# A change to a kernel

A Trainium2 kernel in raw Bass. Each change is traced through the code before it is run; then its result is given, and at the end why.

## The inputs

From the reference program:

~~~python
D_MODEL = 1024
BATCH = 1
SEQ = 128
DEPTH = 1
DEC_BATCH = 1
DEC_SEQ = 128
PAST_LEN = 128
GRID_W = 64
EPS = 1e-6
SSM_WIDTH = D_MODEL // 2
SSM_GROUP = 16
SSM_GROUPS = SSM_WIDTH // SSM_GROUP
SSM_STATE = 64
MLA_HEADS = 8
QK_NOPE = 64
QK_ROPE = 32
V_DIM = 64
Q_RANK = 384
KV_RANK = 256
MLA_WIDTH = MLA_HEADS * V_DIM
MIX_WIDTH = SSM_WIDTH + MLA_WIDTH
IN_WIDTH = SSM_WIDTH + Q_RANK + KV_RANK + QK_ROPE
IN_SPLITS = (SSM_WIDTH, SSM_WIDTH + Q_RANK, SSM_WIDTH + Q_RANK + KV_RANK)
ROPE_BASE = 10000.0
Q_BLOCK = 128
N_KEYS = 128
N_EXPERTS = N_KEYS * N_KEYS
PEER_HEADS = 8
PEER_TOPK = 16
KEY_DIM = 128
TOKEN_BLOCK = 128
kernel_name = "hymba_s5_mla_peer_prefix_dit"
F32 = jnp.float32
~~~

The reference program's inputs, by name, type and shape:

~~~text
x_prompt: float32 [1, 128, 1024]
x_sample: float32 [1, 128, 1024]
c: float32 [1, 1024]
cache_ckv: float32 [1, 1, 128, 256]
cache_krope: float32 [1, 1, 128, 32]
state_ssm: float32 [1, 1, 2, 2, 32, 64]
c_ctx: float32 [1024]
w_mod: float32 [1, 1024, 6144]
b_mod: float32 [1, 6144]
norm1: float32 [1, 1024]
w_in: float32 [1, 1024, 1184]
ssm_lam_re: float32 [1, 2, 32, 64]
ssm_lam_im: float32 [1, 2, 32, 64]
ssm_log_dt: float32 [1, 2, 32]
ssm_b_re: float32 [1, 2, 32, 64, 16]
ssm_b_im: float32 [1, 2, 32, 64, 16]
ssm_c_re: float32 [1, 2, 32, 16, 64]
ssm_c_im: float32 [1, 2, 32, 16, 64]
ssm_d: float32 [1, 512]
w_glu: float32 [1, 512, 512]
q_norm: float32 [1, 384]
w_uq: float32 [1, 384, 768]
kv_norm: float32 [1, 256]
w_uk: float32 [1, 256, 512]
w_uv: float32 [1, 256, 512]
w_out: float32 [1, 1024, 1024]
norm2: float32 [1, 1024]
w_query: float32 [1, 1024, 2048]
sub_keys: float32 [1, 8, 2, 128, 128]
u_table: float32 [1, 16384, 1024]
v_table: float32 [1, 16384, 1024]
final_norm: float32 [1024]
~~~

## The kernel

This version passes the check below. Parts that the changes do not touch are left out, as marked.

~~~python
import math
from contextlib import ExitStack
import numpy as np
import concourse.bass as bass
from concourse import mybir
F32 = mybir.dt.float32
U32 = mybir.dt.uint32
ALU = mybir.AluOpType
ACT = mybir.ActivationFunctionType
AX = mybir.AxisListType
P = 128
G = 2
D = 1024
KD = D // P
EPS = 1e-6
SSM = 512
SG, SN, SP_ = 32, 64, 16
TILES = SG * SN // P
NC = SSM // P
QR, KVR, ROPE, NOPE, VD = 384, 256, 32, 64, 64
HEADS = 8
QK = NOPE + ROPE
SCALE = QK ** -0.5
PH, TOPK, NKEYS = 8, 16, 128
HI = PH * 2
PICKS = PH * TOPK
BATCH = 8
NB = PICKS // BATCH
UNITS = 8
UP = PICKS * G // UNITS
WSLOT = KD * 512
NSLOT = 4
MAGIC = 12582912.0
# ... lines 34 to 36 left out
LOW = -3.0e38
LOADS = ([f"mod{n}" for n in range(4)] + ["in_u", "in_q", "in_kv"] + [f"mod{n}" for n in range(4, 12)]
         + ["uq", "glu", "ukv", "out0", "out1"] + [f"query{n}" for n in range(4)])
def bank_plan():
    order = [(f"mod{n}", 6 + n % 2) for n in range(4)]
# ... lines 42 to 51 left out
    order += [(f"q_{g}_{q}", 2 * g + q) for g in range(G) for q in range(2)]
    order += [("glu0", 4), ("glu1", 5)]
    nxt = [6]
    def ring(name):
        order.append((name, nxt[0] % 8))
        nxt[0] += 1
    for b in range(3):
        ring(f"k{b}")
    for b in range(3):
        ring(f"v{b}")
    for g in range(G):
        for q in range(2):
            ring(f"qT_{g}_{q}")
    for b in range(3):
        for q in range(2):
            ring(f"kT_{b}_{q}")
    for g in range(G):
        for q in range(2 + 2 * g):
            ring(f"s_{g}_{q}")
    for q in range(2):
        ring(f"pT_0_{q}")
    ring("at0")
    for h in range(2):
        ring(f"mix_0_{h}")
    for q in range(4):
        ring(f"pT_1_{q}")
    ring("at1")
    for h in range(2):
        ring(f"mix_1_{h}")
    for q in range(2):
        ring(f"h2T_0_{q}")
    ring("qry_0_0")
    ring("sc_0_0")
    for q in range(2):
        ring(f"h2T_1_{q}")
    ring("qry_1_0")
    ring("sc_1_0")
    for n in range(1, 3):
        for g in range(G):
            ring(f"qry_{g}_{n}")
        for g in range(G):
            ring(f"sc_{g}_{n}")
    order += [(f"acc_0_{h}", h) for h in range(2)]
    order += [(f"{v}_{g}_3", b + g) for v, b in (("qry", 4), ("sc", 6)) for g in range(G)]
    order += [(f"acc_1_{h}", 2 + h) for h in range(2)]
    plan, uses = {}, [0] * 8
    for name, bank in order:
        uses[bank] += 1
        plan[name] = (bank, uses[bank])
    return plan
VEC = {"sh1": 0, "sc1": 1, "g1": 2, "sh2": 3, "sc2": 4, "g2": 5}
def layer(nc, x_prompt, x_sample, c_cols, w_mod, b_mod, norm1, w_in, lam, bmat, cmat, ssm_d, h0,
# ... lines 104 to 107 left out
    with ExitStack() as ctx:
        def sb(name, shape, dt=F32):
            return ctx.enter_context(nc.sbuf_tensor(name, shape, dt))
        def sem(name):
            return ctx.enter_context(nc.semaphore(name))
        ring = sb("ring", [P, NSLOT, WSLOT])
# ... lines 114 to 118 left out
        modrow = sb("modrow", [P, 3, 512])
# ... lines 120 to 127 left out
        ident = sb("ident", [P, P])
# ... lines 129 to 135 left out
        psum = ctx.enter_context(nc.psum_tensor("psum", [P, 8, 512], F32))
        at = [0]
        def part(n):
            at[0] += n
            return small[:, at[0] - n:at[0]]
# ... lines 141 to 145 left out
        DT = 2 * TILES
# ... lines 147 to 184 left out
        def take(n):
            o[0] += n
            return arena[:, o[0] - n:o[0]]
# ... lines 188 to 195 left out
        g1b = arena[:, 0:2048].rearrange("p (g n) -> p g n", g=G)
        n2b = arena[:, 2048:3072]
        tmpB = arena[:, 3072:4096]
        sc2b = arena[:, 19712:21760].rearrange("p (g n) -> p g n", g=G)
        sh2b = arena[:, 21760:23808].rearrange("p (g n) -> p g n", g=G)
# ... lines 201 to 224 left out
        g2b = arena[:, 5120:7168].rearrange("p (g n) -> p g n", g=G)
# ... lines 226 to 234 left out
        modrow_ready = sem("modrow_ready")
# ... lines 236 to 242 left out
        prod_ready, v_ready, g_ready, qd_ready, qp_ready, q_used = (
            sem(n) for n in ("prod_ready", "v_ready", "g_ready", "qd_ready", "qp_ready", "q_used"))
        last_ready = sem("last_ready")
        y_ready, yg_ready, ssm_ready = sem("y_ready"), sem("yg_ready"), sem("ssm_ready")
        q_ready, k_ready, nb_ready, probs_ready = (
            sem(n) for n in ("q_ready", "k_ready", "nb_ready", "probs_ready"))
        h2_ready, sq2_ready, rstd2_ready = sem("h2_ready"), sem("sq2_ready"), sem("rstd2_ready")
        n1_in, n2_in, fn_in = sem("n1_in"), sem("n2_in"), sem("fn_in")
        rows_in = {v: sem(f"{v}_in") for v in ("g1", "sc2", "sh2", "g2")}
        best_ready, gexp_ready, idx_ready = (
            sem(n) for n in ("best_ready", "gexp_ready", "idx_ready"))
        scores_ready = sem("scores_ready")
        staged, stepped = sem("staged"), sem("stepped")
        u_landed = [sem(f"u{k}_landed") for k in range(BATCH)]
        v_landed = [sem(f"v{k}_landed") for k in range(BATCH)]
# ... lines 258 to 261 left out
        block = ctx.enter_context(nc.Block())
        def bank(name, *cut):
            return psum[:, plan[name][0], :]
        def wait_filled(eng, name):
            b, n = plan[name]
            eng.wait_ge(filled[b], n)
        def wait_emptied(eng, name):
            b, n = plan[name]
            eng.wait_ge(emptied[b], n)
        def empties(ins, name):
            ins.then_inc(emptied[plan[name][0]], 1)
        def slot_of(name):
            n = LOADS.index(name)
            return n % NSLOT, 16 * (n // NSLOT + 1)
        def weight(name, cols, k=KD):
            return ring[:, slot_of(name)[0], 0:k * cols].rearrange("p (k n) -> p k n", k=k)
        SRC = {f"mod{n}": (w_mod[:, 512 * n:512 * n + 512].rearrange("(k p) n -> p k n", p=P), KD, 512)
# ... lines 279 to 289 left out
        LAST = {f"mod{n}": f"mod{n}" for n in range(12)}
        LAST |= {"in_u": "u1", "in_q": "cq1", "in_kv": "kv", "glu": "glu1", "uq": "q_1_1", "ukv": "v2",
                 "out0": "mix_1_0", "out1": "mix_1_1"}
        LAST |= {f"query{n}": f"qry_1_{n}" for n in range(4)}
        @block.sync
        def _(sp):
            def spread_rows(v, out):
                for g in range(G):
                    for half in range(2):
                        n = 2 * VEC[v] + half
                        row = 32 * (n % 4) + g
                        sp.dma_start(out[:, g, 512 * half:512 * half + 512],
                                     modrow[row:row + 1, n // 4, :].unsqueeze(1).to_broadcast([1, P, 512])).then_inc(rows_in[v], 16)
            def load(n):
                name = LOADS[n]
                src, k, cols = SRC[name]
                if n >= NSLOT:
                    wait_filled(sp, LAST[LOADS[n - NSLOT]])
                sp.dma_start(weight(name, cols, k), src).then_inc(landed[n % NSLOT], 16)
            sp.dma_start(ccol[:, :, :], c_cols).then_inc(c_in, 16)
            sp.dma_start(lam_sb, lam).then_inc(s5_in, 16)
            sp.dma_start(iota[:, :], iota_in).then_inc(s5_in, 16)
            load(0)
            sp.dma_start(ident[:, :], ident_in).then_inc(cst_in, 16)
            sp.wait_ge(pool_step, 1)
            for j in range(4):
                sp.dma_start(brow[32 * j:32 * j + G, :, :],
                             b_mod.rearrange("(k j) n -> j k n", j=4)[j:j + 1].to_broadcast([G, 3, 512])).then_inc(cst_in, 16)
            for n in range(1, 4):
                load(n)
            sp.dma_start(x[:, 0, :], x_prompt).then_inc(x_in, 16)
            sp.dma_start(x[:, 1, :], x_sample).then_inc(x_in, 16)
            sp.dma_start(n1b, norm1.to_broadcast([P, D])).then_inc(n1_in, 16)
            sp.dma_start(h0_sb, h0).then_inc(b_in, 16)
            sp.dma_start(bm, bmat).then_inc(b_in, 16)
# ... lines 325 to 329 left out
            for n in range(5, len(LOADS)):
                if LOADS[n] == "mod7":
                    sp.wait_ge(latent_ready, 2)
                load(n)
                if LOADS[n] == "in_kv":
                    sp.dma_start(qnb, q_norm.to_broadcast([P, QR])).then_inc(norm_in, 16)
                    sp.dma_start(kvb, kv_norm.to_broadcast([P, KVR])).then_inc(norm_in, 16)
                if LOADS[n] == "mod6":
                    wait_filled(sp, "kv")
                    sp.dma_start(ckvn[:, 1, :], cache_ckv).then_inc(cache_in, 16)
                if LOADS[n] == "out0":
                    sp.wait_ge(modrow_ready, 2)
                    sp.wait_ge(last_ready, 2 * TILES + 1)
                    spread_rows("sc2", sc2b)
                    spread_rows("sh2", sh2b)
                    sp.wait_ge(ssm_ready, 2)
                    sp.dma_start(n2b, norm2.to_broadcast([P, D])).then_inc(n2_in, 16)
                    spread_rows("g1", g1b)
                if LOADS[n] == "query1":
                    wait_filled(sp, "at1")
                    sp.dma_start(keys_sb, keys).then_inc(keys_in, 16)
            sp.wait_ge(h2_ready, 2)
            sp.dma_start(fnb, final_norm.to_broadcast([P, D])).then_inc(fn_in, 16)
            for g in range(G):
                wait_filled(sp, f"sc_{g}_3")
            spread_rows("g2", g2b)
            for g, y in enumerate((y_prompt, y_sample)):
                sp.wait_ge(y_out_ready, g + 1)
                sp.dma_start(y, h[:, g, :]).then_inc(stored, 16)
            sp.wait_ge(stored, 5 * 16)
        @block.tensor
        def _(pe):
            def start(name):
                b, n = plan[name]
                if n > 1:
                    pe.wait_ge(emptied[b], n - 1)
                return psum[:, b, :]
            def finish(ins, name):
                ins.then_inc(filled[plan[name][0]], 1)
            def arrived(name):
                s, n = slot_of(name)
                pe.wait_ge(landed[s], n)
            def mod_chunk(n):
                arrived(f"mod{n}")
                out, w, j = start(f"mod{n}"), weight(f"mod{n}", 512), 32 * (n % 4)
                for k in range(KD):
                    mm = pe.matmul(out[j:j + G, :], scol[:, k, :], w[:, k, :], start=k == 0, stop=k == KD - 1,
                                   tile_position=(0, j))
                finish(mm, f"mod{n}")
            def mod_pair(n):
                outs = []
                for m in (n, n + 1):
                    arrived(f"mod{m}")
                    outs.append((start(f"mod{m}"), weight(f"mod{m}", 512), 32 * (m % 4)))
                for k in range(KD):
                    for i, (out, w, j) in enumerate(outs):
                        mm = pe.matmul(out[j:j + G, :], scol[:, k, :], w[:, k, :], start=k == 0, stop=k == KD - 1,
                                       tile_position=(0, j))
                        if k == KD - 1:
                            finish(mm, f"mod{n + i}")
            def broadcast(v, g):
                for half in range(2):
                    n = 2 * VEC[v] + half
                    name, j = f"bc_{v}_{g}_{half}", 32 * (n % 4)
                    out = start(name)
                    mm = pe.matmul(out, ident[:, j + g:j + g + 1].to_broadcast([P, P]), modrow[:, n // 4, :], start=True, stop=True)
                    finish(mm, name)
            def transposes(name, sources, rows=P):
                out = start(name)
                for i, src in enumerate(sources):
                    mm = pe.transpose(out[0:rows, P * i:P * i + P], src, ident[:, :])
                finish(mm, name)
            pe.wait_ge(silu_ready, 1)
            for n in range(4):
                mod_chunk(n)
            pe.wait_ge(cst_in, 80)
            pe.wait_ge(modrow_ready, 1)
            for g in range(G):
                broadcast("sc1", g)
# ... lines 409 to 416 left out
            def tokens(ap, d):
                ap = ap.rearrange("p (g t) -> p g t", g=G)
                return ap[:, :, ::-1] if d else ap
            def s5_in_mm(tp, d):
                if tp:
                    pe.wait_ge(bu_used, 2 * (tp - 1) + d + 1)
                pe.wait_ge(pad_ready, 2 * (2 * tp + d + 1))
                for i in range(2):
                    tile = 2 * tp + i
                    for r in range(2):
                        mm = pe.matmul(psum[:, 2 * d + i, 256 * r:256 * r + 256],
                                       pads[tile % 4][:, r, :], tokens(uT[:, tile // 4, :], d), start=True, stop=True)
                mm.then_inc(bu_ready, 1)
            def s5_in(tp):
                for d in range(2):
                    s5_in_mm(tp, d)
# ... lines 433 to 452 left out
            def query_latent(g):
                arrived("in_q")
                arrived("in_kv")
                out = start(f"cq{g}")
                for k in range(KD):
                    mm = pe.matmul(out[:, 0:QR], hT[:, k, P * g:P * g + P], wq[:, k, :], start=k == 0, stop=k == KD - 1)
                for k in range(KD):
                    mm = pe.matmul(out[:, QR:QR + ROPE], hT[:, k, P * g:P * g + P], wkv[:, k, KVR:KVR + ROPE],
                                   start=k == 0, stop=k == KD - 1)
                finish(mm, f"cq{g}")
            def key_latents():
                out = start("kv")
                for g in range(G):
                    for k in range(KD):
                        mm = pe.matmul(out[:, KVR * g:KVR * g + KVR], hT[:, k, P * g:P * g + P], wkv[:, k, 0:KVR],
                                       start=k == 0, stop=k == KD - 1)
                finish(mm, "kv")
# ... lines 470 to 484 left out
            def s5_out(tp):
                for d in range(2):
                    s5_out_mm(tp, d)
            def attention_queries(g, q):
                arrived("uq")
                w, out = weight("uq", HEADS * QK, 3), start(f"q_{g}_{q}")
                for k in range(3):
                    mm = pe.matmul(out[:, 0:384], cqT[:, g, k, :], w[:, k, 384 * q:384 * q + 384],
                                   start=k == 0, stop=k == 2)
                finish(mm, f"q_{g}_{q}")
# ... lines 495 to 504 left out
            for tp in range(2, TILES // 2):
# ... lines 506 to 511 left out
                if tp == 7:
# ... lines 513 to 515 left out
                    for g in range(G):
                        wait_emptied(pe, f"cqT{g}")
                    pe.wait_ge(bu_used, TILES)
                    for q in range(2):
                        attention_queries(0, q)
# ... lines 521 to 524 left out
                if tp % 4 == 3:
                    pe.wait_ge(q_used, 2 * tp + 3)
                    pe.sem_inc(filled[4 + tp // 4], 1)
            pe.wait_ge(last_ready, 2 * TILES + 1)
            finish(pe.transpose(start("hlast")[0:2 * DT, 0:P], hlast, ident[:, :]), "hlast")
            for q in range(2):
# ... lines 531 to 545 left out
            for m, name in enumerate("kv"):
                for b in range(3):
                    out = start(f"{name}{b}")
                    for k in range(2):
                        mm = pe.matmul(out, ckvT[b][:, k, :], w[:, 2 * m + k, :], start=k == 0, stop=k == 1)
                    finish(mm, f"{name}{b}")
            for g in range(G):
                pe.wait_ge(q_ready, g + 1)
                for q in range(2):
                    transposes(f"qT_{g}_{q}", [qtok[:, g, a, :] for a in range(4 * q, 4 * q + 4)], QK)
            pe.wait_ge(k_ready, 3)
            for b in range(3):
                wait_emptied(pe, f"k{b}")
                for q in range(2):
                    transposes(f"kT_{b}_{q}", [ktok[:, b, a, :] for a in range(4 * q, 4 * q + 4)], QK)
            for b in range(3):
                for q in range(2):
                    wait_emptied(pe, f"kT_{b}_{q}")
            for g in range(G):
                per, nb_, b0 = (4, 1, 0) if g == 0 else (2, 2, 1)
                wait_emptied(pe, f"qT_{g}_0")
                wait_emptied(pe, f"qT_{g}_1")
                for q in range(2 + 2 * g):
                    out = start(f"s_{g}_{q}")
                    for a in range(per):
                        mm = pe.matmul(out[:, nb_ * P * a:nb_ * P * (a + 1)], qT[0:QK, g, per * q + a, :],
                                       kT[0:QK, per * q + a, b0:b0 + nb_, :], start=True, stop=True)
                    finish(mm, f"s_{g}_{q}")
            for b in range(3):
                wait_emptied(pe, f"v{b}")
            def attended(g):
                pe.wait_ge(probs_ready, g + 1)
                for q in range(2 + 2 * g):
                    transposes(f"pT_{g}_{q}", [probs[:, P * i:P * i + P] for i in range(4 * q, 4 * q + 4)])
                for q in range(2 + 2 * g):
                    wait_emptied(pe, f"pT_{g}_{q}")
                out = start(f"at{g}")
                for pair in range(HEADS // 2):
                    for b in range(1 + g):
                        for r in (0, VD):
                            a = 2 * pair + r // VD
                            mm = pe.matmul(out[r:r + VD, P * pair:P * pair + P],
                                           vtok[:, g + b, VD * a:VD * a + VD], prT[:, (1 + g) * a + b, :],
                                           start=b == 0, stop=b == g, tile_position=(0, r))
                finish(mm, f"at{g}")
            def out_projection(g):
                pe.wait_ge(ssm_ready, 2)
                for half in range(2):
                    arrived(f"out{half}")
                    w, out = weight(f"out{half}", 512), start(f"mix_{g}_{half}")
                    for k in range(KD):
                        if k == 4:
                            wait_emptied(pe, f"at{g}")
                        mm = pe.matmul(out, mixT[:, k, P * g:P * g + P], w[:, k, :], start=k == 0, stop=k == KD - 1)
                    finish(mm, f"mix_{g}_{half}")
            def h2_transposed(g):
                pe.wait_ge(h2_ready, g + 1)
                for q in range(2):
                    transposes(f"h2T_{g}_{q}", [h[:, g, P * k:P * k + P] for k in range(4 * q, 4 * q + 4)])
                for q in range(2):
                    wait_emptied(pe, f"h2T_{g}_{q}")
            def queries(g, n):
                arrived(f"query{n}")
                w, out = weight(f"query{n}", 512), start(f"qry_{g}_{n}")
                for i in range(4):
                    for k in range(KD):
                        mm = pe.matmul(out[:, P * i:P * i + P], w[:, k, P * i:P * i + P], hT[:, k, P * g:P * g + P],
                                       start=k == 0, stop=k == KD - 1)
                finish(mm, f"qry_{g}_{n}")
            def scores(g, n):
                wait_emptied(pe, f"qry_{g}_{n}")
                out = start(f"sc_{g}_{n}")
                for i in range(4):
                    mm = pe.matmul(out[:, P * i:P * i + P], qryT[:, (2 * n + g) % 4, i, :], keys_sb[:, 4 * n + i, :],
                                   start=True, stop=True)
                finish(mm, f"sc_{g}_{n}")
            def accumulate(g, it, first=False, last=False):
                if first:
                    for half in range(2):
                        start(f"acc_{g}_{half}")
                for k in range(BATCH):
                    pe.wait_ge(diag_ready, BATCH * it + (k + 2))
                    pe.wait_ge(v_landed[k], 16 * (it + 1))
                    for half in range(2):
                        mm = pe.matmul(bank(f"acc_{g}_{half}"), diag[:, k, :], v_rows[k][:, 512 * half:512 * half + 512],
                                       start=first and k == 0, stop=last and k == BATCH - 1)
                        if last and k == BATCH - 1:
                            finish(mm, f"acc_{g}_{half}")
                    if not (last and k == BATCH - 1):
                        mm.then_inc(v_free, 1)
            attended(0)
            out_projection(0)
            attended(1)
            out_projection(1)
            h2_transposed(0)
            queries(0, 0)
            pe.wait_ge(keys_in, 16)
            scores(0, 0)
            h2_transposed(1)
            queries(1, 0)
            scores(1, 0)
            wait_filled(pe, "qry_1_0")
            pe.sem_inc(v_free, BATCH // 2)
            for n in range(1, 4):
                for g in range(G):
                    queries(g, n)
                for g in range(G):
                    scores(g, n)
                if n == 1:
                    wait_filled(pe, "qry_1_1")
                    pe.sem_inc(v_free, BATCH // 2)
                if n == 2:
                    accumulate(0, 0, first=True)
            for g in range(G):
                if g:
                    accumulate(g, NB, first=True)
                with pe.Fori(NB * g + 1, NB * g + NB - 1) as it:
                    accumulate(g, it)
                accumulate(g, NB * g + NB - 1, last=True)
                if g == 0:
                    wait_filled(pe, "acc_0_1")
                    pe.sem_inc(v_free, 1)
        @block.scalar
        def _(act):
            n = [0]
            def step(ins):
                n[0] += 1
                ins.then_inc(act_step, 1)
                act.wait_ge(act_step, n[0])
            def evacuate(dst, src, name, last=True):
                wait_filled(act, name)
                ins = act.copy(dst, src)
                if last:
                    empties(ins, name)
# ... lines 680 to 685 left out
            def mod_evac(m):
                j = 32 * (m % 4)
                evacuate(modrow[j:j + G, m // 4, :], bank(f"mod{m}")[j:j + G, :], f"mod{m}")
# ... lines 689 to 697 left out
            def soft_exp(u):
                act.wait_ge(best_ready, u + 1)
                cut = gate[:, bass.ds(UP * u, UP)]
                act.activation(cut, cut, ACT.Exp).then_inc(gexp_ready, 1)
            for g in range(G):
                for q in range(2):
                    evacuate(hT[:, 4 * q:4 * q + 4, P * g:P * g + P], bank(f"hT_{g}_{q}").rearrange("p (k n) -> p k n", k=4),
                             f"hT_{g}_{q}")
            def input_evac(i):
                evacuate(uT[:, 2 * i:2 * i + 2, :], bank(f"u{i}"), f"u{i}")
            def square(src, width, col, count):
                act.activation(junk5[:, 0:width], src, ACT.Square, accum_out=ms_a[:, col:col + 1]).then_inc(sq_ready, 1)
                act.wait_ge(sq_ready, count)
            def fill_pads(tp, d):
                if d:
                    act.wait_ge(bu_ready, 2 * tp + 1)
                elif tp >= 2:
                    act.wait_ge(bu_ready, 2 * (tp - 1))
                for i in range(2):
                    tile = 2 * tp + i
                    j = tile % 4
                    act.copy(pads[j][32 * j:32 * j + 32, :, :],
                             fbT[32 * j:32 * j + 32, d * 4 + tile // 4:16:8, :]).then_inc(pad_ready, 1)
# ... lines 721 to 766 left out
            for i in range(2):
                wait_filled(act, f"glu{i}")
                empties(act.activation(sgT[:, 2 * i:2 * i + 2, :], bank(f"glu{i}"), ACT.Sigmoid), f"glu{i}")
            for b in range(3):
                evacuate(ktok[:, b, :, 0:NOPE], bank(f"k{b}").rearrange("p (a d) -> p a d", a=HEADS), f"k{b}")
            for b in range(3):
                evacuate(vtok[:, b, :], bank(f"v{b}"), f"v{b}")
            for b in range(3):
                for q in range(2):
                    evacuate(kT[0:QK, 4 * q:4 * q + 4, b, :],
                             bank(f"kT_{b}_{q}")[0:QK, :].rearrange("p (a n) -> p a n", a=4), f"kT_{b}_{q}")
            for g in range(G):
                per, nb_ = (4, 1) if g == 0 else (2, 2)
                act.wait_ge(nb_ready, g + 1)
                if g:
                    wait_filled(act, "pT_0_1")
                for a in range(HEADS):
                    w = nb_ * P
                    ins = act.activation(probs[:, w * a:w * a + w],
                                         bank(f"s_{g}_{a // per}")[:, w * (a % per):w * (a % per) + w], ACT.Exp,
                                         bias=nb[:, a:a + 1], scale=SCALE, accum_out=rs[:, a:a + 1])
                    if a % per == per - 1:
                        empties(ins, f"s_{g}_{a // per}")
                    else:
                        step(ins)
                for q in range(2 + 2 * g):
                    evacuate(prT[:, 4 * q:4 * q + 4, :], bank(f"pT_{g}_{q}").rearrange("p (a n) -> p a n", a=4),
                             f"pT_{g}_{q}")
                act.wait_ge(stored, 3 * 16)
                evacuate(mixT[:, 4:8, P * g:P * g + P], bank(f"at{g}").rearrange("p (a n) -> p a n", a=4), f"at{g}")
            def turned(g):
                for q in range(2):
                    evacuate(hT[:, 4 * q:4 * q + 4, P * g:P * g + P],
                             bank(f"h2T_{g}_{q}").rearrange("p (k n) -> p k n", k=4), f"h2T_{g}_{q}")
            def scored(g, n):
                cut = s_sb[:, 2048 * g + 512 * n:2048 * g + 512 * n + 512]
                evacuate(cut, bank(f"sc_{g}_{n}"), f"sc_{g}_{n}")
                wait_emptied(act, f"sc_{g}_{n}")
                act.sem_inc(scores_ready, 1)
            def query(g, n):
                if n >= 2:
                    wait_filled(act, f"sc_{g}_{n - 2}")
                evacuate(qryT[:, (2 * n + g) % 4, :, :], bank(f"qry_{g}_{n}").rearrange("p (i n) -> p i n", i=4), f"qry_{g}_{n}")
            act.sem_inc(gel_ready, 1)
            act.sem_inc(diag_ready, 1)
            def weigh(it):
                act.wait_ge(u_free, BATCH * (it + 2))
                act.activation(gel[:, 0:BATCH], dots[:, 0:BATCH], ACT.Gelu_apprx_tanh).then_inc(gel_ready, 1)
                act.wait_ge(wts_ready, it + 1)
                for k in range(BATCH):
                    act.wait_ge(v_free, BATCH * it + (k + 1))
                    act.activation(diag[:, k, :], ident[:, :], ACT.Copy, scale=wts[:, k:k + 1]).then_inc(diag_ready, 1)
            turned(0)
            query(0, 0)
# ... lines 821 to 828 left out
                if n == 2:
                    weigh(0)
                query(1, n)
                for g in range(G):
                    scored(g, n)
                soft_exp(n - 1)
            with act.Fori(1, UNITS - 2) as j:
                weigh(2 * j)
                soft_exp(j + 2)
                weigh(2 * j + 1)
            with act.Fori(2 * (UNITS - 2), 2 * NB) as it:
                weigh(it)
        @block.gpsimd
        def _(pool):
            n = [0]
            def step(ins):
                n[0] += 1
                ins.then_inc(pool_step, 1)
                pool.wait_ge(pool_step, n[0])
            step(pool.memset(brow[:, :, :], 0.0))
            step(pool.memset(modrow[:, :, :], 0.0))
            step(pool.memset(half_neg[:, :], -0.5))
            step(pool.memset(pads3[:, :, :, :], 0.0))
            def inverse_root(out, src, width, ready, signal):
                pool.wait_ge(*ready)
                for lo, hi, w in width:
                    step(pool.tensor_scalar(src[:, lo:hi], src[:, lo:hi], 1.0 / w, EPS, ALU.mult, ALU.add))
                pool.tensor_tensor(out, src, half_neg[:, 0:src.shape[1]], ALU.pow).then_inc(signal, 1)
            inverse_root(rstd, ms, [(0, 2, D)], (sq_ready, 2), rstd_ready)
            for g in range(G):
# ... lines 859 to 865 left out
            def pairs(first, last):
                with pool.Fori(first, last) as tp:
# ... lines 868 to 872 left out
                    for d in range(2):
# ... lines 874 to 883 left out
                        for r, op in ((0, ALU.subtract), (1, ALU.add)):
                            a_, b_ = (qm[:, d, 2 * r + e, :].rearrange("p (i n) -> p i n", i=2)[:, :, P - 1] for e in range(2))
                            pool.tensor_tensor(hlast[:, bass.ds(TILES * (2 * d + r) + 2 * tp, 2)], a_, b_,
                                               op).then_inc(last_ready, 1)
            pairs(0, 3)
            inverse_root(rstd_a, ms_a, [(0, 2, QR), (2, 4, KVR)], (sq_ready, 6), rstd_ready)
            pairs(3, TILES // 2)
            wait_emptied(pool, "hlast")
            for b in range(3):
                pool.tensor_copy(ktok[:, b, :, NOPE:QK], krope[:, b:b + 1, :].to_broadcast([P, HEADS, ROPE])).then_inc(k_ready, 1)
            for g in range(G):
                inverse_root(rstd_2[:, g:g + 1], ms_2[:, g:g + 1], [(0, 1, D)], (sq2_ready, g + 1), rstd2_ready)
# ... lines 896 to 912 left out
        def _(dve):
            n = [0]
            def step(ins):
                n[0] += 1
                ins.then_inc(dve_step, 1)
                dve.wait_ge(dve_step, n[0])
            def tt(out, a, b, op):
                step(dve.tensor_tensor(out, a, b, op))
# ... lines 921 to 957 left out
            dve.wait_ge(pool_step, 2)
            dve.tensor_tensor(modrow[:, 0, :], modrow[:, 0, :], brow[:, 0, :], ALU.add).then_inc(modrow_ready, 1)
            dve.wait_ge(x_in, 32)
            for g in range(G):
                dve.tensor_tensor_reduce(out=junk1, in0=x[:, g, :], in1=x[:, g, :], scale=1.0, scalar=0.0,
                                         op0=ALU.mult, op1=ALU.add, accum_out=ms[:, g:g + 1]).then_inc(sq_ready, 1)
                dve.wait_ge(sq_ready, g + 1)
            def modulated(g, scale_, shift, norm, tmp, root, signal):
                for half in range(2):
                    cut = slice(512 * half, 512 * half + 512)
# ... lines 968 to 985 left out
            def spread(v):
                return v.unsqueeze(2).to_broadcast([P, DT, 32])
# ... lines 988 to 1000 left out
            def rotary(dst, src, tmp, heads, tail):
                cs = rope[:, 0:1, :].to_broadcast([P, heads, ROPE])
                sn = rope[:, 1:2, :].to_broadcast([P, heads, ROPE])
                step(dve.tensor_tensor(tmp[:, 0], src, cs, ALU.mult))
                for r in range(2):
                    for s_ in range(2):
                        at_, of = 16 * r + 8 * s_, 16 * r + 8 * (1 - s_)
                        step(dve.tensor_tensor(tmp[:, 1, :, at_:at_ + 8], src[:, :, of:of + 8], sn[:, :, at_:at_ + 8], ALU.mult))
                tail(dve.tensor_tensor(dst, tmp[:, 0], tmp[:, 1], ALU.add))
# ... lines 1010 to 1030 left out
            def view(ap):
                return ap.rearrange("p (i g t) -> p i g t", i=2, g=G)
            dve.wait_ge(fb_ready, 1)
            dve.wait_ge(tab_ready, 1)
            def pairs(first, last):
                with dve.Fori(first, last) as tp:
                    def table(tab, d):
                        return tab[:, bass.ds(TILES * d + 2 * tp, 2), :].unsqueeze(2).to_broadcast([P, 2, G, P])
# ... lines 1039 to 1047 left out
                    for d in range(2):
                        dve.wait_ge(qp_ready, 4 * tp + 1)
                        for r in range(2):
                            dve.wait_ge(v_ready, 4 * tp + (2 * d + r + 2))
                            for i in range(2):
                                for g in range(G):
                                    cut = slice(256 * i + P * g, 256 * i + P * g + P)
                                    start_ = init[:, bass.ds(DT * r + TILES * d + 2 * tp + i, 1)] if g else 0.0
                                    dve.tensor_tensor_scan(
                                        gm[:, d, r, cut], rad[:, bass.ds(TILES * d + 2 * tp + i, 1)].to_broadcast([P, P]),
                                        vm[:, d, r, cut], start_, ALU.mult, ALU.add).then_inc(g_ready, 1)
                        dve.wait_ge(g_ready, 16 * tp + (8 * d + 8))
                        dve.wait_ge(q_used, 2 * tp + 1)
                        dve.wait_ge(last_ready, 4 * tp + 1)
                        for k, (r, tab) in enumerate(((0, cos_t), (1, sin_t))):
                            dve.tensor_tensor(view(qm[:, d, k, :]), view(gm[:, d, r, :]), table(tab, d),
# ... lines 1064 to 1078 left out
            for m in range(4, 12):
                wait_emptied(dve, f"mod{m}")
            dve.tensor_tensor(modrow[:, 1:3, :], modrow[:, 1:3, :], brow[:, 1:3, :], ALU.add).then_inc(modrow_ready, 1)
            for g in range(G):
                for q in range(2):
# ... lines 1084 to 1104 left out
            def softmax(g):
                per = 4 if g == 0 else 2
                for q in range(2 + 2 * g):
                    wait_filled(dve, f"s_{g}_{q}")
                    step(dve.tensor_reduce(mx[:, per * q:per * q + per],
                                           bank(f"s_{g}_{q}").rearrange("p (a n) -> p a n", a=per), AX.X, ALU.max))
                dve.tensor_scalar(nb, mx, -SCALE, None, ALU.mult).then_inc(nb_ready, 1)
                for q in range(2 + 2 * g):
                    wait_emptied(dve, f"s_{g}_{q}")
                step(dve.reciprocal(rr, rs))
                pv = probs[:, 0:HEADS * P * (1 + g)].rearrange("p (a n) -> p a n", a=HEADS)
                dve.tensor_tensor(pv, pv, rr.unsqueeze(2).to_broadcast([P, HEADS, P * (1 + g)]),
                                  ALU.mult).then_inc(probs_ready, 1)
            def residual(g):
                for half in range(2):
                    name, cut = f"mix_{g}_{half}", slice(512 * half, 512 * half + 512)
                    wait_filled(dve, name)
                    empties(dve.tensor_tensor(tmpB[:, cut], bank(name), g1b[:, g, cut], ALU.mult), name)
                    wait_emptied(dve, name)
                    tt(x[:, g, cut], x[:, g, cut], tmpB[:, cut], ALU.add)
                dve.tensor_tensor_reduce(out=junk2, in0=x[:, g, :], in1=x[:, g, :], scale=1.0, scalar=0.0,
                                         op0=ALU.mult, op1=ALU.add, accum_out=ms_2[:, g:g + 1]).then_inc(sq2_ready, 1)
                dve.wait_ge(sq2_ready, g + 1)
            def norm2_of(g):
                dve.wait_ge(rstd2_ready, g + 1)
                step(dve.scalar_tensor_tensor(h[:, g, :], x[:, g, :], rstd_2[:, g:g + 1], sc2b[:, g, :], ALU.mult, ALU.mult))
                dve.tensor_tensor(h[:, g, :], h[:, g, :], sh2b[:, g, :], ALU.add).then_inc(h2_ready, 1)
            softmax(0)
            softmax(1)
            for v in ("sc2", "sh2", "g1"):
                dve.wait_ge(rows_in[v], 64)
            dve.wait_ge(n2_in, 16)
            for g in range(G):
                step(dve.scalar_tensor_tensor(sc2b[:, g, :], sc2b[:, g, :], 1.0, n2b, ALU.add, ALU.mult))
            residual(0)
            norm2_of(0)
            residual(1)
            norm2_of(1)
            dve.wait_ge(h2_ready, 2)
            def find(u, heads=(0, 2)):
                dve.wait_ge(scores_ready, 2 * (u % 4) + u // 4 + 1)
                lo, hi = heads
                n, tables = hi - lo, slice(2 * lo, 2 * hi)
                rows = [s_sb[:, NKEYS * (4 * u + r):NKEYS * (4 * u + r + 1)] for r in range(2 * lo, 2 * hi)]
                top16(rows, s2, tops[:, tables], topi[:, tables])
                step(dve.tensor_copy(topf[:, tables], topi[:, tables]))
                pair = tops[:, tables].rearrange("p (a r) n -> p a r n", r=2)
# ... lines 1152 to 1160 left out
                else:
                    step(ins)
            def top16(rows, spare, out_v, out_i):
                for first in (0, 8):
                    src = rows if first == 0 else [spare[:, r, :] for r in range(len(rows))]
                    for r, row in enumerate(src):
                        last = dve.max(out_v[:, r, first:first + 8], row)
                    step(last)
                    for r, row in enumerate(src):
                        last = dve.max_index(out_i[:, r, first:first + 8], out_v[:, r, first:first + 8], row)
                        if first == 0:
                            last = dve.match_replace(spare[:, r, :], out_v[:, r, 0:8], row, LOW)
                    step(last)
            def gates(u):
                return gate[:, UP * u:UP * u + UP].rearrange("p (a n) -> p a n", a=2)
# ... lines 1176 to 1195 left out
            def normalise(u):
                dve.wait_ge(gexp_ready, u + 1)
                step(dve.tensor_reduce(ssum, gates(u), AX.X, ALU.add))
                step(dve.reciprocal(rsum, ssum))
                step(dve.tensor_tensor(gates(u), gates(u), rsum.unsqueeze(2).to_broadcast([P, 2, TOPK]), ALU.mult))
            def products(g, it):
                for k in range(BATCH):
                    if k == 0:
                        dve.wait_ge(gel_ready, it + 1)
                    dve.wait_ge(u_landed[k], 16 * (it + 1))
                    dve.wait_ge(u_free, BATCH * (it + 1) + (k - 1))
                    dve.tensor_tensor_reduce(out=junk4 if k % 2 else junk3, in0=u_rows[k], in1=h[:, g, :], scale=1.0, scalar=0.0,
                                             op0=ALU.mult, op1=ALU.add, accum_out=dots[:, k:k + 1]).then_inc(u_free, 1)
            def weights(it):
                dve.wait_ge(gel_ready, it + 2)
                dve.wait_ge(diag_ready, BATCH * it + 1)
                dve.tensor_tensor(wts[:, 0:BATCH], gel[:, 0:BATCH], gate[:, bass.ds(BATCH * it, BATCH)],
                                  ALU.mult).then_inc(wts_ready, 1)
            def add_experts(g):
                dve.wait_ge(rows_in["g2"], 64)
                for half in range(2):
                    name, cut = f"acc_{g}_{half}", slice(512 * half, 512 * half + 512)
                    wait_filled(dve, name)
                    empties(dve.tensor_tensor(out2[:, cut], bank(name), g2b[:, g, cut], ALU.mult), name)
                    wait_emptied(dve, name)
                    tt(x[:, g, cut], x[:, g, cut], out2[:, cut], ALU.add)
                dve.tensor_tensor_reduce(out=out2, in0=x[:, g, :], in1=x[:, g, :], scale=1.0, scalar=0.0,
                                         op0=ALU.mult, op1=ALU.add, accum_out=ms_f[:, g:g + 1]).then_inc(sqf_ready, 1)
                dve.wait_ge(sqf_ready, g + 1)
            def finish_group(g):
                dve.wait_ge(rstdf_ready, g + 1)
                dve.wait_ge(fn_in, 16)
                dve.scalar_tensor_tensor(h[:, g, :], x[:, g, :], rstd_f[:, g:g + 1], fnb,
                                         ALU.mult, ALU.mult).then_inc(y_out_ready, 1)
            def weigh(g, it):
                products(g, it)
                weights(it)
# ... lines 1233 to 1263 left out
def rope_tables(tokens=P, grid=64, base=10000.0):
    half = ROPE // 2
    inv = (1.0 / (np.float32(base) ** (np.arange(0, half, 2, dtype=np.float32) / np.float32(half)))).astype(np.float32)
    row = (np.arange(tokens) // grid).astype(np.float32)[:, None] * inv
    col = (np.arange(tokens) % grid).astype(np.float32)[:, None] * inv
    ang = np.concatenate([row, row, col, col], axis=-1)
    sign = np.where((np.arange(ROPE) // (ROPE // 4)) % 2 == 0, -1.0, 1.0)
    return np.stack([np.cos(ang), np.sin(ang) * sign], axis=1).astype(np.float32)
def by_state(a):
    a = np.asarray(a)
    lead = a.shape[:-2]
    a = a.reshape(lead + (TILES, 2, SN))
    n = len(lead)
    return np.ascontiguousarray(a.transpose((n + 1, n + 2) + tuple(range(n + 1)))).reshape(P, -1)
def block_diagonal(a):
    a = np.asarray(a).reshape(2, TILES, 2, SN, SP_)
    out = np.zeros((2, SN, 2, TILES, 2, SP_), a.dtype)
    for e in range(2):
        out[e, :, :, :, e, :] = a[:, :, e].transpose(2, 0, 1, 3)
    return out.reshape(P, 2 * TILES, 32)
def kernel(**inputs):
# ... lines 1285 to 1288 left out
    arrays = {
# ... lines 1290 to 1304 left out
        "iota_in": np.tile(np.arange(P, dtype=np.float32), (P, 1)),
# ... lines 1306 to 1309 left out
    aps = {k: nc.dram_tensor(k, v.shape, F32, kind="ExternalInput").ap() for k, v in arrays.items()}
    aps |= {k: nc.dram_tensor(k, s, F32, kind="ExternalOutput").ap() for k, s in outs.items()}
# ... lines 1312 to 1316 left out
~~~

## The check

Each version is built for the chip and then run in the instruction-level simulator with its race detector on. The run must end, and the outputs must be finite and agree with the reference within bounds. A version can fail by a data race, a semaphore race, a deadlock, NaN or inf, wrong values, a read of memory that it has not written, or a refusal by the build. The simulator fills memory that was never written with NaN and refuses most reads of bytes that still belong to an earlier tile.

## Change 1, to the kernel above

~~~diff
--- before.py
+++ after.py
@@ -68,11 +68,18 @@
     for g in range(G):
         for q in range(2 + 2 * g):
             ring(f"s_{g}_{q}")
+    for g in range(G):
+        for h in range(2):
+            ring(f"row_g1_{g}_{h}")
     for q in range(2):
         ring(f"pT_0_{q}")
     ring("at0")
     for h in range(2):
         ring(f"mix_0_{h}")
+    for g in range(G):
+        for v in ("sc2", "sh2"):
+            for h in range(2):
+                ring(f"row_{v}_{g}_{h}")
     for q in range(4):
         ring(f"pT_1_{q}")
     ring("at1")
@@ -93,6 +100,7 @@
             ring(f"sc_{g}_{n}")
     order += [(f"acc_0_{h}", h) for h in range(2)]
     order += [(f"{v}_{g}_3", b + g) for v, b in (("qry", 4), ("sc", 6)) for g in range(G)]
+    order += [(f"row_g2_{g}_{h}", 4 + 2 * g + h) for g in range(G) for h in range(2)]
     order += [(f"acc_1_{h}", 2 + h) for h in range(2)]
     plan, uses = {}, [0] * 8
     for name, bank in order:
@@ -248,7 +256,7 @@
             sem(n) for n in ("q_ready", "k_ready", "nb_ready", "probs_ready"))
         h2_ready, sq2_ready, rstd2_ready = sem("h2_ready"), sem("sq2_ready"), sem("rstd2_ready")
         n1_in, n2_in, fn_in = sem("n1_in"), sem("n2_in"), sem("fn_in")
-        rows_in = {v: sem(f"{v}_in") for v in ("g1", "sc2", "sh2", "g2")}
+        g1_ready, sh2_ready, g2_ready = sem("g1_ready"), sem("sh2_ready"), sem("g2_ready")
         best_ready, gexp_ready, idx_ready = (
             sem(n) for n in ("best_ready", "gexp_ready", "idx_ready"))
         scores_ready = sem("scores_ready")
@@ -293,13 +301,6 @@
         LAST |= {f"query{n}": f"qry_1_{n}" for n in range(4)}
         @block.sync
         def _(sp):
-            def spread_rows(v, out):
-                for g in range(G):
-                    for half in range(2):
-                        n = 2 * VEC[v] + half
-                        row = 32 * (n % 4) + g
-                        sp.dma_start(out[:, g, 512 * half:512 * half + 512],
-                                     modrow[row:row + 1, n // 4, :].unsqueeze(1).to_broadcast([1, P, 512])).then_inc(rows_in[v], 16)
             def load(n):
                 name = LOADS[n]
                 src, k, cols = SRC[name]
@@ -337,22 +338,14 @@
                 if LOADS[n] == "mod6":
                     wait_filled(sp, "kv")
                     sp.dma_start(ckvn[:, 1, :], cache_ckv).then_inc(cache_in, 16)
-                if LOADS[n] == "out0":
-                    sp.wait_ge(modrow_ready, 2)
-                    sp.wait_ge(last_ready, 2 * TILES + 1)
-                    spread_rows("sc2", sc2b)
-                    spread_rows("sh2", sh2b)
+                if LOADS[n] == "query0":
                     sp.wait_ge(ssm_ready, 2)
                     sp.dma_start(n2b, norm2.to_broadcast([P, D])).then_inc(n2_in, 16)
-                    spread_rows("g1", g1b)
                 if LOADS[n] == "query1":
                     wait_filled(sp, "at1")
                     sp.dma_start(keys_sb, keys).then_inc(keys_in, 16)
             sp.wait_ge(h2_ready, 2)
             sp.dma_start(fnb, final_norm.to_broadcast([P, D])).then_inc(fn_in, 16)
-            for g in range(G):
-                wait_filled(sp, f"sc_{g}_3")
-            spread_rows("g2", g2b)
             for g, y in enumerate((y_prompt, y_sample)):
                 sp.wait_ge(y_out_ready, g + 1)
                 sp.dma_start(y, h[:, g, :]).then_inc(stored, 16)
@@ -391,6 +384,13 @@
                 for half in range(2):
                     n = 2 * VEC[v] + half
                     name, j = f"bc_{v}_{g}_{half}", 32 * (n % 4)
+                    out = start(name)
+                    mm = pe.matmul(out, ident[:, j + g:j + g + 1].to_broadcast([P, P]), modrow[:, n // 4, :], start=True, stop=True)
+                    finish(mm, name)
+            def spread_row(v, g):
+                for half in range(2):
+                    n = 2 * VEC[v] + half
+                    name, j = f"row_{v}_{g}_{half}", 32 * (n % 4)
                     out = start(name)
                     mm = pe.matmul(out, ident[:, j + g:j + g + 1].to_broadcast([P, P]), modrow[:, n // 4, :], start=True, stop=True)
                     finish(mm, name)
@@ -571,6 +571,9 @@
                         mm = pe.matmul(out[:, nb_ * P * a:nb_ * P * (a + 1)], qT[0:QK, g, per * q + a, :],
                                        kT[0:QK, per * q + a, b0:b0 + nb_, :], start=True, stop=True)
                     finish(mm, f"s_{g}_{q}")
+            pe.wait_ge(modrow_ready, 2)
+            for g in range(G):
+                spread_row("g1", g)
             for b in range(3):
                 wait_emptied(pe, f"v{b}")
             def attended(g):
@@ -635,6 +638,9 @@
                         mm.then_inc(v_free, 1)
             attended(0)
             out_projection(0)
+            for g in range(G):
+                spread_row("sc2", g)
+                spread_row("sh2", g)
             attended(1)
             out_projection(1)
             h2_transposed(0)
@@ -656,6 +662,8 @@
                     pe.sem_inc(v_free, BATCH // 2)
                 if n == 2:
                     accumulate(0, 0, first=True)
+            for g in range(G):
+                spread_row("g2", g)
             for g in range(G):
                 if g:
                     accumulate(g, NB, first=True)
@@ -775,6 +783,14 @@
                 for q in range(2):
                     evacuate(kT[0:QK, 4 * q:4 * q + 4, b, :],
                              bank(f"kT_{b}_{q}")[0:QK, :].rearrange("p (a n) -> p a n", a=4), f"kT_{b}_{q}")
+            def spread_evac(v, rows, signal):
+                for g in range(G):
+                    for half in range(2):
+                        name = f"row_{v}_{g}_{half}"
+                        wait_filled(act, name)
+                        empties(act.copy(rows[:, g, 512 * half:512 * half + 512], bank(name)), name)
+                        wait_emptied(act, name)
+                act.sem_inc(signal, 1)
             for g in range(G):
                 per, nb_ = (4, 1) if g == 0 else (2, 2)
                 act.wait_ge(nb_ready, g + 1)
@@ -789,6 +805,10 @@
                         empties(ins, f"s_{g}_{a // per}")
                     else:
                         step(ins)
+                if g == 0:
+                    spread_evac("g1", g1b, g1_ready)
+                else:
+                    spread_evac("sh2", sh2b, sh2_ready)
                 for q in range(2 + 2 * g):
                     evacuate(prT[:, 4 * q:4 * q + 4, :], bank(f"pT_{g}_{q}").rearrange("p (a n) -> p a n", a=4),
                              f"pT_{g}_{q}")
@@ -832,6 +852,7 @@
                 for g in range(G):
                     scored(g, n)
                 soft_exp(n - 1)
+            spread_evac("g2", g2b, g2_ready)
             with act.Fori(1, UNITS - 2) as j:
                 weigh(2 * j)
                 soft_exp(j + 2)
@@ -1127,15 +1148,19 @@
                 dve.wait_ge(sq2_ready, g + 1)
             def norm2_of(g):
                 dve.wait_ge(rstd2_ready, g + 1)
+                dve.wait_ge(sh2_ready, 1)
                 step(dve.scalar_tensor_tensor(h[:, g, :], x[:, g, :], rstd_2[:, g:g + 1], sc2b[:, g, :], ALU.mult, ALU.mult))
                 dve.tensor_tensor(h[:, g, :], h[:, g, :], sh2b[:, g, :], ALU.add).then_inc(h2_ready, 1)
             softmax(0)
             softmax(1)
-            for v in ("sc2", "sh2", "g1"):
-                dve.wait_ge(rows_in[v], 64)
             dve.wait_ge(n2_in, 16)
             for g in range(G):
-                step(dve.scalar_tensor_tensor(sc2b[:, g, :], sc2b[:, g, :], 1.0, n2b, ALU.add, ALU.mult))
+                for half in range(2):
+                    name, cut = f"row_sc2_{g}_{half}", slice(512 * half, 512 * half + 512)
+                    wait_filled(dve, name)
+                    empties(dve.scalar_tensor_tensor(sc2b[:, g, cut], bank(name), 1.0, n2b[:, cut], ALU.add, ALU.mult), name)
+                    wait_emptied(dve, name)
+            dve.wait_ge(g1_ready, 1)
             residual(0)
             norm2_of(0)
             residual(1)
@@ -1212,7 +1237,7 @@
                 dve.tensor_tensor(wts[:, 0:BATCH], gel[:, 0:BATCH], gate[:, bass.ds(BATCH * it, BATCH)],
                                   ALU.mult).then_inc(wts_ready, 1)
             def add_experts(g):
-                dve.wait_ge(rows_in["g2"], 64)
+                dve.wait_ge(g2_ready, 1)
                 for half in range(2):
                     name, cut = f"acc_{g}_{half}", slice(512 * half, 512 * half + 512)
                     wait_filled(dve, name)
~~~

### Trace

1. The diff, in order.
- `bank_plan`: 4 `row_g1` entries after `s_1_*`, 8 `row_sc2`/`row_sh2` after `mix_0_*`, 4 `row_g2` in banks 4 to 7 before `acc_1`. `bank_plan` is partly left out (its early entries), but the ring part is printed.
- Semaphores: `rows_in` goes; `g1_ready`, `sh2_ready`, `g2_ready` come.
- sync: `spread_rows` and its waits go; the `n2b` DMA moves from the `out0` hook to `query0`.
- tensor: `spread_row` reads `ident` and `modrow`, and is called for g1, sc2/sh2 and g2.
- scalar: `spread_evac` fills `g1b`, `sh2b`, `g2b`.
- vector: sc2 is read from PSUM into `sc2b`; waits are renamed.

2. Banks by hand, with `nxt` starting at 6. k: 6,7,0. v: 1,2,3. qT: 4,5,6,7. kT: 0 to 5. s_0: 6,7. s_1: 0 to 3. row_g1: 4,5,6,7. pT_0: 0,1. at0: 2. mix_0: 3,4. sc2_0: 5,6. sh2_0: 7,0. sc2_1: 1,2. sh2_1: 3,4. pT_1: 5,6,7,0. at1: 1. mix_1: 2,3. h2T_0: 4,5. qry_0_0: 6. sc_0_0: 7. h2T_1: 0,1. qry_1_0: 2. sc_1_0: 3. n=1: qry 4,5 and sc 6,7. n=2: qry 0,1 and sc 2,3. Twelve new entries shift the later ring by 4.

3. Do the fixed entries still follow the ring? `acc_0` takes banks 0,1 after `qry_*_2`, which `query` on ACT empties. `accumulate(0, 0, first=True)` is issued after `scores` of n=2, and each `scores` waits `wait_emptied(pe, f"qry_{g}_{n}")`. qry_3 takes 4,5 after qry_1; sc_3 takes 6,7 after sc_1. `acc_1` takes 2,3 after sc_2. PE order equals list order per bank, so every `emptied[b] >= n-1` names the right predecessor.

4. Can row_g1 block? `row_g1_0_*` needs kT_2_0 and kT_2_1 emptied, which ACT does before its softmax loop. `row_g1_1_*` needs s_0_0 and s_0_1, emptied by the g=0 Exp calls, which stand before `spread_evac("g1", ...)`. PE also waits `modrow_ready` 2, incremented by DVE before its softmax work. ACT then finds all four rows filled and goes on to pT_0. No cycle.

5. Can sc2/sh2 block? PE has issued mix_0_0 and mix_0_1. sc2_0_0 needs pT_0-era bank 5 (row_g1_0_1), emptied; sh2_0_1 and sc2_1_0 need pT_0_0 and pT_0_1; sc2_1_1 needs at0, emptied by ACT in g=0. The tight ones are sh2_1_0 (bank 3, after mix_0_0) and sh2_1_1 (bank 4, after mix_0_1): both need DVE `residual(0)`. DVE reaches it after `softmax(1)`, `n2_in`, four sc2 reads and `g1_ready`. `softmax(1)` needs the s_1 banks emptied, done by ACT before its sh2 evacuation. The four sc2 rows are filled before PE stops at sh2_1_0. `g1_ready` came in g=0. `residual(0)` does not wait for `sh2_ready`; `norm2_of(0)` does. So bank 3 is emptied, sh2_1 fills, ACT raises `sh2_ready`, and PE proceeds to `attended(1)`.

6. Does the moved `n2b` DMA arrive? `query0` is load 20 and waits for `LAST["glu"]`, glu1. Before it, out1 waits for q_1_1. Neither depends on DVE's sc2 reads. The hook then waits `ssm_ready` 2 and issues the DMA. The next hook waits for at1, after the DMA has been issued. `out0` and `out1` are loaded earlier, so `out_projection(0)` is fed. No cycle.

7. Can row_g2 block? Banks 4 to 7 follow qry_0_3, qry_1_3, sc_0_3, sc_1_3, all emptied by ACT in its n=3 trip. The four rows use four banks, so PE issues them without waiting for `spread_evac("g2")`. ACT waits for rows that follow `accumulate(0, 0)`, whose diagonals came from the earlier `weigh(0)`. `v_free` for those is 4 plus 4, incremented after n=0 and n=1. It closes.

8. Values. `modrow` is zeroed on all 128 partitions and `brow` too, so unused rows are 0. g1 has n=4,5, giving chunk 1, rows g and 32+g; g2 has n=10,11, giving chunk 2, rows 64+g and 96+g. A column of `ident` broadcast as stationary selects row j+g into every output partition, the same row that `spread_rows` copied. Each output is 512 fp32, one bank, with `start=True`. The new sc2 expression is still (row + 1) * norm2, half by half.

9. Legality. The DVE instruction has one PSUM input and one SBUF input, which the Trainium skill's PSUM page allows (at most one tensor from PSUM). ACT copies from PSUM to SBUF in fp32. GpSimd touches none of it.

10. Arena overlays: are old contents still needed? For `sc2b`/`sh2b` the removed wait was `last_ready` 2*TILES+1. PE waits that before `hlast`, and both DVE (through filled s banks) and ACT are behind PE there. For `g2b` the removed waits were sc_0_3 and sc_1_3 filled; ACT itself ran `scored(g, 3)` first, with the same waits. `n2b` keeps `ssm_ready`.

11. `g1b` (arena 0:2048) formerly waited `ssm_ready` 2; ACT writes it now without that wait. Who can still use the bytes? The glu matmuls: ACT waited for glu0 and glu1 filled. The gated product that raises `ssm_ready` is in omitted lines. The old DVE code waited for `g1` rows, themselves behind `ssm_ready`, directly after `softmax(1)`, so if DVE makes that product it stands before the `softmax(0)` call, in the unprinted stretch ahead of it. ACT writes `g1b` only after `nb_ready` 1 from `softmax(0)`, after many `dve_step` waits, and the PSUM page calls the VectorE queue strict FIFO. That orders the bytes, with a residue of doubt since the product's line and engine are unseen.

12. Same-engine ordering: every `spread_evac` copy is followed by `wait_emptied(act, name)`, then `act.sem_inc(signal, 1)`, so the signal follows completion. Each sc2 write on DVE is followed by `wait_emptied(dve, name)` before `norm2_of` reads it. `add_experts` waits `g2_ready` 1. On each bank PE starts the next tenant only after the previous one was emptied, so increments of `emptied` stay ordered.

13. Weighing: banks, counts, values and cross-engine waits close. The riskiest new access is the early ACT write of `g1b`, closed by `act.wait_ge(nb_ready, g + 1)` together with row_g1 filled, provided the gated product is on DVE before the softmax. The forecast is a pass; a data race on `g1b` is the main alternative.

Verdict before the run: it passes the check (chance of passing: 77 in 100).

### Result

The version deadlocked.

~~~text
DeadlockException: Deadlock detected!
simulate(): machine quiescent with 27 timeline(s) still parked — deadlock:
  core 0 I-118: parked on SemWait { wait: SyncWait { sync_type: semaphore, id: 101, ant_name: Some("bank1_filled"), wait_mode: sem_ge_imm, wait_value: Some(10), wait_reg: None }, receive_overhead_ns: 0 }
  core 0 I-1794: parked on SemWait { wait: SyncWait { sync_type: semaphore, id: 100, ant_name: Some("bank0_filled"), wait_mode: sem_ge_imm, wait_value: Some(8), wait_reg: None }, receive_overhead_ns: 8 }
  core 0 I-2370: parked on SemWait { wait: SyncWait { sync_type: semaphore, id: 167, ant_name: Some("sq2_ready"), wait_mode: sem_ge_imm, wait_value: Some(1), wait_reg: None }, receive_overhead_ns: 35 }
  core 0 I-3241: parked on SemWait { wait: SyncWait { sync_type: semaphore, id: 108, ant_name: Some("bank0_emptied"), wait_mode: sem_ge_imm, wait_value: Some(7), wait_reg: None }, receive_overhead_ns: 11 }
  core 0 I-856: parked on SemWait { wait: SyncWait { sync_type: semaphore, id: 108, ant_name: Some("bank0_emptied"), wait_mode: sem_ge_imm, wait_value: Some(7), wait_reg: None }, receive_overhead_ns: 29 }
[cut]
~~~

## Trying a fix

The printed part of the message, which is cut, shows two timelines at `bank0_emptied` 7, one at `bank0_filled` 8, one at `sq2_ready` 1 (Pool, awaiting `residual(0)`) and one at `bank1_filled` 10 (likely sync, at1). The four new `row_g1` ring entries push `pT_0` from banks 4,5 to 0,1, directly behind `s_1_0` and `s_1_1`. PE cannot start `pT_0_0` until ACT empties `s_1_0`; ACT does that in its g=1 trip, but stands in g=0 waiting for `pT_0_0`. DVE waits for the same emptying in `softmax(1)`. `at0` in bank 2 repeats the slip. The g=0 tenants need banks outside `s_1`: fixing `row_g1` at 4 to 7 without advancing `nxt` cures all three. The early `g1b` write also lost its `ssm_ready` wait; ACT regains it.

~~~diff
--- before.py
+++ after.py
@@ -69,7 +69,5 @@
         for q in range(2 + 2 * g):
             ring(f"s_{g}_{q}")
-    for g in range(G):
-        for h in range(2):
-            ring(f"row_g1_{g}_{h}")
+    order += [(f"row_g1_{g}_{h}", 4 + 2 * g + h) for g in range(G) for h in range(2)]
     for q in range(2):
         ring(f"pT_0_{q}")
@@ -807,4 +805,5 @@
                         step(ins)
                 if g == 0:
+                    act.wait_ge(ssm_ready, 2)
                     spread_evac("g1", g1b, g1_ready)
                 else:
~~~

`pT_0` returns to 4,5, `at0` to 6 and `mix_0` to 7,0; ACT empties their `row_g1` predecessors before needing them. The eight sc2/sh2 entries take 1 to 7 and 0, so later ring banks match the original. `sh2_1` waits only for `mix_0` to be emptied, which `residual(0)` does without `sh2_ready`. The added ACT wait likely closes, since the gated product must precede `softmax(0)` on DVE. Hidden risk: an unseen arena overlay or race behind the deadlock. A pass is likely. Chance of passing: 85 in 100.

The patched version passed the check.

The passing run confirms that the deadlock is gone (not run on a chip). The fixed `row_g1` banks cure it, and sc2, sh2 and g2 needed no repair. Two sentences of the try are too broad: `mix_0_1` is a g=0 name, yet in the patched plan it follows `s_1_0` in bank 0, not a `row_g1` entry. That is safe, because ACT empties `s_1_0` in its g=1 trip before any wait of its own that depends, directly or through other engines, on `mix_0_1`; `row_g1`, `pT_0` and `at0`, which ACT awaits in its g=0 trip, need banks outside `s_1`. The forecast's "must precede `softmax(0)` on DVE" rests on left-out lines.

## Why change 1 failed

The rule comes from the code: `start` waits `pe.wait_ge(emptied[b], n - 1)`, so a name cannot be filled before the previous tenant of its bank is released. Before the change, `pT_0` and `at0` sat in banks 4, 5 and 6, outside those of `s_1`. A chip would hang too (not run): the Trainium skill's page on debugging hangs names unsatisfiable semaphore waits as a cause.

The trace in hindsight. Step 4 went wrong. It ended with "ACT then finds all four rows filled and goes on to pT_0. No cycle", without asking who frees bank 0 for `pT_0_0`. Step 2 had already printed "s_1: 0 to 3" and "pT_0: 0,1".

Step 5 built on the gap: it took the `s_1` banks as emptied "by ACT before its sh2 evacuation", a point never reached. It also took `mix_0_0` and `mix_0_1` as issued and `at0` as emptied in ACT's g=0 trip, while PE never gets past `pT_0_0`. Step 3's statement that PE order equals list order per bank shows only that the counts name the right predecessor, not that it is ever released. Step 13 therefore closed banks and waits wrongly.

The possible race on `g1b` in steps 11 and 13 was not the failure reported.

To carry over. When names are inserted into a shared ring of PSUM banks, recompute the tenant before each later name and check that the engine releasing it does not first wait, directly or through the waits of other engines, for the later name to be filled. Here that meant `s_1_0` before `pT_0_0`.
